# A change to a kernel

A Trainium2 kernel in raw Bass. Each change is traced through the code before it is run; then its result is given, and at the end why.

## The inputs

From the reference program:

~~~python
D_MODEL = 1024
BATCH = 1
SEQ = 256
DEPTH = 2
GRID_W = 64
CTX_LEN = 256
EPS = 1e-6
N_MOD = 6
HEAD_DIM = 64
N_Q_HEADS = 8
N_KV_HEADS = 2
Q_PER_KV = N_Q_HEADS // N_KV_HEADS
WINDOW = 128
ATTN_BLOCK = 128
BAND = 3 * ATTN_BLOCK
ROPE_BASE = 10000.0
FNET_GROUPS = 4
FNET_GROUP_DIM = 128
FNET_WIDTH = FNET_GROUPS * FNET_GROUP_DIM
HYENA_WIDTH = 512
HYENA_ORDER = 2
SHORT_CONV = 3
FILTER_EMB = 33
FILTER_BANDS = (FILTER_EMB - 1) // 2
FILTER_HIDDEN = 64
DECAY_TARGET = 1e-2
FAST_DECAY_PCT = 0.3
SLOW_DECAY_PCT = 1.5
ATTN_WIDTH = N_Q_HEADS * HEAD_DIM
KV_WIDTH = N_KV_HEADS * HEAD_DIM
N_BRANCHES = 3
Q_OFF = 0
K_OFF = Q_OFF + ATTN_WIDTH
V_OFF = K_OFF + KV_WIDTH
F_OFF = V_OFF + KV_WIDTH
H_OFF = F_OFF + FNET_WIDTH
G_OFF = H_OFF + (HYENA_ORDER + 1) * HYENA_WIDTH
IN_WIDTH = G_OFF + N_BRANCHES * D_MODEL
N_EXPERTS = 16
N_GROUPS = 4
EXPERTS_PER_GROUP = N_EXPERTS // N_GROUPS
TOP_K = 2
EXPERT_FF = 1024
EXPERT_BLOCK = 128
~~~

The reference program's inputs, by name, type and shape:

~~~text
x: float32 [1, 256, 1024]
c: float32 [1, 1024]
ctx: float32 [1, 256, 1024]
c_ctx: float32 [1024]
w_mod: float32 [2, 1024, 6144]
b_mod: float32 [2, 6144]
norm_mix: float32 [2, 1024]
norm_ffn: float32 [2, 1024]
w_in: float32 [2, 1024, 5888]
attn_sink: float32 [2, 8]
conv_w: float32 [2, 3, 1536]
conv_b: float32 [2, 1536]
filt_w1: float32 [2, 33, 64]
filt_b1: float32 [2, 64]
filt_freq: float32 [2, 64]
filt_w2: float32 [2, 64, 64]
filt_b2: float32 [2, 64]
filt_w3: float32 [2, 64, 2048]
hyena_bias: float32 [2, 2, 512]
w_branch_attn: float32 [2, 512, 1024]
w_branch_fnet: float32 [2, 512, 1024]
w_branch_hyena: float32 [2, 512, 1024]
w_out: float32 [2, 1024, 1024]
w_router: float32 [1024, 16]
b_router: float32 [16]
w_exp_gate: float32 [2, 16, 1024, 1024]
w_exp_up: float32 [2, 16, 1024, 1024]
w_exp_down: float32 [2, 16, 1024, 1024]
norm_final: float32 [1024]
~~~

## The kernel

This version passes the check below. Parts that the changes do not touch are left out, as marked.

~~~python
from contextlib import ExitStack
import concourse.bass as bass
from concourse import mybir
F32 = mybir.dt.float32
F32R = mybir.dt.float32r
I32 = mybir.dt.int32
ALU = mybir.AluOpType
ACT = mybir.ActivationFunctionType
AX = mybir.AxisListType
P = 128
D = 1024
KB = D // P
SEQ = 256
DEPTH = 2
# ... lines 15 to 20 left out
CH = 512
# ... lines 22 to 41 left out
C_EXP = C_MASK + 2 * 512
C_END = C_EXP + 64
# ... lines 44 to 49 stand in the diff
    return NH // NKV * g + (j ^ g)
def plan_jobs(l):
    T = tokens_of(l)
    S = list(range(len(T) // 2))
# ... lines 54 to 65 stand in the diff
        job("dve", "in", l, "kv", tb)
    for tb in T:
        job("act", "in", l, "f", tb)
    for tb in range(4):
        job("act", "kT", l, tb)
    for tb in T:
        job("act", "qT", l, tb)
    for s in S:
        for g in range(5):
            if g < 4:
                job("act", "fp", l, s, g)
# ... lines 77 to 95 left out
    for tb in T:
# ... lines 97 to 104 left out
    for tb in T:
        for half in range(2):
# ... lines 107 to 133 left out
def hybrid_kernel(nc, A, out):
# ... lines 135 to 144 left out
    DONE = {n: i + 1 for i, n in enumerate(order)}
    TAKEN, seen = {}, {"act": 0, "dve": 0}
    for n in order:
        seen[taker[n]] += 1
        TAKEN[n] = seen[taker[n]]
# ... lines 150 to 169 left out
        for key, _, _ in mix[n_mix:until]:
# ... lines 171 to 180 left out
    with ctx:
        def sb(name, shape, dt=F32):
            return ctx.enter_context(nc.sbuf_tensor(name, shape, dt))
        def sem(name):
            return ctx.enter_context(nc.semaphore(name))
# ... lines 186 to 191 left out
        hT = sb("hT", [P, KB, 512])
        work_at = -(-nc.sbuf_base // 32) * 32
        work = sb("work", [P, 8192])
        mixed_at = -(-nc.sbuf_base // 32) * 32
        mixed = sb("mixed", [P, 7168])
# ... lines 197 to 213 left out
        made_spectra = [spectra, mixed[:, 0:5120].rearrange("p (o b n) -> p o b n", o=2, b=5)]
# ... lines 215 to 221 left out
        w3 = [mixed[:, at:at + 1024].rearrange("p (o n) -> p o n", o=2) for at in (0, 6144)]
        decay = [t.rearrange("p (i n) -> p i n", i=2) for t in (mixed[:, 1024:2048], work[:, 6144:7168])]
# ... lines 224 to 230 stand in the diff
        B_bc = work[:, 2048:4096].rearrange("p (s n) -> p s n", s=2)
        G_bc = work[:, 4096:6144].rearrange("p (s n) -> p s n", s=2)
        hrow = work[:, 6144:8192].rearrange("p (i n) -> p i n", i=2)
        h2row = [hrow[:, 0, :], hrow[:, 1, :], mixed[:, 4096:5120], mixed[:, 5120:6144]]
        four = work[:, 0:1280]
        P_buf = work[:, 0:3120].rearrange("p (i g n) -> p i g n", i=3, g=2)
        PT = work[:, 3120:5168].rearrange("p (i g k n) -> p i g k n", i=2, g=2, k=4)
        inv_sum = work[:, 5632:6144].rearrange("p (i g n) -> p i g n", i=2, g=2)
        stage = work[:, 0:3072].rearrange("p (i j n) -> p i j n", i=2, j=3)
        Yspec = work[:, 0:4096].rearrange("p (s b n) -> p s b n", s=2, b=4)
        hy_tmp = work[:, 4096:5120].rearrange("p (i n) -> p i n", i=2)
        rope_tmp = work[:, 4096:5120].rearrange("p (i n) -> p i n", i=2)
        krow = work[:, 5120:5632].rearrange("p (t n) -> p t n", t=4)
        conv_w = [mixed[:, at:at + 2048].rearrange("p (j n) -> p j n", j=4) for at in (5120, 3072)]
        qrow = work[:, 6144:8192].rearrange("p (t n) -> p t n", t=4)
        got_a = lent(0, 4096).rearrange("p (i n) -> p i n", i=4)
        got_b = lent(4096, 4096).rearrange("p (i n) -> p i n", i=4)
# ... lines 248 to 257 left out
        hexp = mixed[:, 5120:6144].rearrange("p (i n) -> p i n", i=2)
# ... lines 259 to 299 left out
        w_tok = sb("w_tok", [P, 2, 4])
# ... lines 301 to 308 left out
        x_dram = nc.dram_tensor("x_dram", (P * 2, D), F32, kind="Internal").ap()
# ... lines 310 to 327 left out
        mm_done = sem("mm_done")
        act_took = sem("act_took")
        dve_took = sem("dve_took")
# ... lines 331 to 335 left out
        ab_loaded = sem("ab_loaded")
        g_loaded = sem("g_loaded")
        squared = sem("squared")
        scaled = sem("scaled")
        var_ready = sem("var_ready")
        root_ready = sem("root_ready")
        rows_ready = sem("rows_ready")
        filt_loaded = [sem(f"filt_loaded{i}") for i in range(DEPTH)]
        taps_loaded = [sem(f"taps_loaded{i}") for i in range(DEPTH)]
        four_loaded = sem("four_loaded")
        bias_loaded = sem("bias_loaded")
        sin_in = sem("sin_in")
        spec_stored = [sem(f"spec_stored{i}") for i in range(2)]
        spec_loaded = sem("spec_loaded")
        x_loaded = sem("x_loaded")
        x_stored = sem("x_stored")
        split_hi = sem("split_hi")
        split_lo = sem("split_lo")
        split_used = sem("split_used")
        hT_high = sem("hT_high")
        mT_high = sem("mT_high")
# ... lines 357 to 393 left out
        got_loaded = [sem(f"got_loaded{i}") for i in range(4)]
        got_ready = sem("got_ready")
        combined = sem("combined")
# ... lines 397 to 399 left out
        over = [{n: sem(f"over{l}_{n}") for n in ("w", "idx", "xs", "xt", "xe", "gu", "s", "h", "ht", "he", "d", "ys",
                                                  "st", "got", "pace")} for l in range(DEPTH)]
        ctx.enter_context(nc.allow_non_contiguous_dma(reason="small vectors laid along the partitions"))
# ... lines 403 to 409 stand in the diff
            at = 2048 if g else 4608
            return mixed[:, at:at + CH], mixed[:, at + CH:at + 2 * CH]
# ... lines 412 to 463 left out
        def _(sp):
            owner = [None] * N_RAW
            def wait_place(i):
                if owner[i] is not None:
                    sp.wait_ge(owner[i][0], owner[i][1])
            def conv_weights(l, c):
                if c == 2:
                    sp.wait_ge(conv_done, 3 * T_BEFORE[l] + len(tokens_of(l)))
                w, loaded = conv_w[c % 2], convw_loaded[c % 2]
                sp.dma_start(w[:, 0:3, :], A["conv_w"][l, :, c * HY:(c + 1) * HY].partition_broadcast(P)).then_inc(loaded, 16)
                sp.dma_start(w[:, 3, :], A["conv_b"][l, c * HY:(c + 1) * HY].partition_broadcast(P)).then_inc(loaded, 16)
            def conv_rows(l, c, s):
                i = 3 * T_BEFORE[l] + c * len(tokens_of(l)) + 2 * s
                for b in range(2):
                    sp.wait_ge(hp_stored[b], 16 * (i // 2 + 1))
                for tt in range(2):
                    if i >= 2:
                        sp.wait_ge(conv_done, i - 1)
                    for j in range(3):
                        r = tt * P + j
                        sp.dma_start(stage[:, i % 2, j, :], hp_dram[2 * l + s, r:r + P, c * HY:(c + 1) * HY])\
                            .then_inc(stage_loaded[i % 2], 16)
                    i += 1
            for dst, src in filter_weights(0):
                sp.dma_start(dst, src).then_inc(filt_loaded[0], 16)
            for u in range(KB):
                dst, loaded, _ = unit_at(u)
                sp.dma_start(dst, unit_src(u)).then_inc(loaded, 16)
                if u == 1:
                    for to, w in tap_weights(0):
                        sp.dma_start(to, w).then_inc(taps_loaded[0], 16)
                if u == 3:
                    sp.dma_start(const[:, :], A["k_const"]).then_inc(const_loaded, 16)
            owner[3] = (unit_used, 1)
            n = 0
            for l in range(DEPTH):
                until = layer_start[l + 1] if l + 1 < DEPTH else len(mix)
                while n < until:
                    key, src, last = mix[n]
# ... lines 503 to 508 left out
                    for half in range(2):
                        wait_place(2 * s + half)
                        part = slice(half * k2, (half + 1) * k2)
                        sp.dma_start(dst[:, part, :], src[:, part, :]).then_inc(slot_loaded[2 * s + half], 16)
# ... lines 513 to 516 left out
                    if key[0] == "in":
                        seqs = range(len(tokens_of(l)) // 2)
                        if key[2] == "x1":
                            sp.wait_ge(mm_done, DONE[("hT", l, 0, 0, 0)])
                            if l == 0:
                                sp.wait_ge(mod_stored, 64)
                                sp.wait_ge(zero_stored, 64)
                            conv_weights(l, 0)
                            for o in range(2):
                                sp.wait_ge(spec_stored[o], 16 * (l + 1))
# ... lines 527 to 535 left out
                def load(e, p):
                    i = position(e, p) % N_RAW
                    if isinstance(e, int) and e == 0 and p < N_RAW:
                        wait_place(i)
                        if i // 2 == 2:
                            sp.wait_ge(mm_done, DONE[("o", l, 1, tokens_of(l)[-1])])
                    else:
                        sp.wait_ge(lo_done, ready_at(e, p) + (l * PER_LAYER - N_RAW))
# ... lines 544 to 559 left out
                with sp.If(busiest > P):
# ... lines 561 to 573 left out
                    sp.wait_ge(o["d"], NE * OVER_BLOCKS[l])
            sp.wait_ge(final_ready, 1)
            sp.dma_start(out[0, 0:P, :], final_rows[:, 0, :]).then_inc(out_stored, 16)
            sp.wait_ge(final_ready, 2)
            sp.dma_start(out[0, P:2 * P, :], final_rows[:, 1, :]).then_inc(out_stored, 16)
            sp.wait_ge(out_stored, 32)
        @block.gpsimd
        def _(pool):
            def rows_of(l, j):
                return mod_dram[l, :, j, :].partition_broadcast(P)
# ... lines 584 to 627 left out
            pool.dma_start(B_bc, rows_of(0, 0)).then_inc(ab_loaded, 16)
            pool.dma_start(A_bc, rows_of(0, 1)).then_inc(ab_loaded, 16)
            def store_spectra(l):
                for o in range(2):
                    pool.wait_ge(dve_took, TAKEN[("fk", l, o, 4)])
                    pool.dma_start(spec_dram[l, :, o * 5 * HY:(o + 1) * 5 * HY],
                                   made_spectra[l][:, o, :, :].rearrange("p b n -> p (b n)")).then_inc(spec_stored[o], 16)
            store_spectra(0)
# ... lines 636 to 644 stand in the diff
                    pool.wait_ge(spec_stored[o], 16 * (l + 1))
                pool.dma_start(spectra.rearrange("p o b n -> p (o b n)"), spec_dram[l]).then_inc(spec_loaded, 16)
                u0, u1 = UNITS_BEFORE[l + 1], UNITS_BEFORE[l + 2]
                pool.wait_ge(mm_done, DONE[("qT", l, T[-1])])
                load_unit(l, u0)
                pool.wait_ge(mm_done, DONE[("fy", l, len(T) // 2 - 1, 3)])
                pool.dma_start(hy_bias, A["hyena_bias"][l].partition_broadcast(P)).then_inc(bias_loaded, 16)
                pool.wait_ge(mm_done, DONE[("pv", l, T[-1], NH // NKV - 1)])
                bias_rows(u0 // KB)
                pool.wait_ge(y_ready, 2 * (T_BEFORE[l] + len(T)))
                pool.wait_ge(mm_done, DONE[("c", l, 1, len(T) // 2 - 1, 1)])
                if l:
                    pool.dma_start(G_bc, rows_of(l, 2)).then_inc(g_loaded, 16)
                for u in range(u0 + 1, u1):
# ... lines 659 to 661 left out
                    if u > u0 + KB and u % KB == 3:
                        pool.wait_ge(mod_stored, 64 * (u // KB))
                        bias_rows(u // KB)
                        if l == 0 and u // KB == 2:
                            pool.dma_start(G_bc, rows_of(l, 2)).then_inc(g_loaded, 16)
                pool.wait_ge(mm_done, DONE[("g", l, 2, 1, T[-1])])
# ... lines 668 to 674 left out
                pool.dma_start(B_bc, rows_of(l, 3)).then_inc(ab_loaded, 16)
                pool.dma_start(A_bc, rows_of(l, 4)).then_inc(ab_loaded, 16)
                for k, tb in enumerate(T):
                    if k == len(T) - 1:
                        pool.wait_ge(dve_took, TAKEN[("o", l, 1, T[-1])])
                        pool.dma_start(G_bc, rows_of(l, 5)).then_inc(g_loaded, 16)
                    pool.wait_ge(rows_ready, ROWS_AT[l, 1] + k + 1)
                    pool.dma_start(h2_of[l][tb * P:(tb + 1) * P, :], h2row[k]).then_inc(h2_stored[k % 2], 16)
# ... lines 683 to 687 left out
                pool.wait_ge(scattered, 16 * 2 * (T_BEFORE[l] + len(T)))
# ... lines 689 to 693 left out
                for b in range(2):
                    pool.wait_ge(h2_stored[b], 16 * (T_BEFORE[l] + len(T)) // 2)
                if l + 1 < DEPTH:
                    pool.wait_ge(dve_took, TAKEN[("tot", l)])
# ... lines 698 to 716 left out
                pool.wait_ge(dve_took, TAKEN[("tot", l)])
# ... lines 718 to 737 left out
                for k, tb in enumerate(T):
                    for i2, got in ((0, got_a), (1, got_b)):
                        pool.indirect_dma_start(got[:, k, :], None, ys_dram[:, :],
                                                bass.IndirectOffsetOnAxis(ap=idx_tok[:, i2, tb:tb + 1], axis=0),
                                                bounds_check=P * NE - 1, oob_is_err=False).then_inc(got_loaded[k], 16)
                with pool.If(busiest > P):
                    for k, tb in enumerate(T):
                        pool.wait_ge(got_loaded[k], 32 * (l + 1))
                        for i2, got in ((0, got_a), (1, got_b)):
                            pool.indirect_dma_start(got[:, k, :], None, ys_over[l][:, :],
                                                    bass.IndirectOffsetOnAxis(ap=idx_beyond[:, i2, tb:tb + 1], axis=0),
                                                    bounds_check=P * m_over - 1, oob_is_err=False).then_inc(o["got"], 16)
                    pool.wait_ge(o["got"], 32 * len(T))
# ... lines 751 to 756 stand in the diff
                    store_spectra(l + 1)
                    pool.wait_ge(x_stored, 32)
            pool.dma_start(final_w, A["norm_final"].partition_broadcast(P)).then_inc(final_loaded, 16)
            pool.wait_ge(final_loaded, 16)
        @block.scalar
        def _(act):
            took = [0]
            def take(name):
                assert taker[name] == "act" and TAKEN[name] == took[0] + 1, name
                took[0] += 1
                act.wait_ge(mm_done, DONE[name])
                return bank[(DONE[name] - 1) % N_BANK]
            act.dma_start(c_raw[:, 0, :], A["c"].rearrange("o (p k) -> p (o k)", p=P)).then_inc(c_loaded, 16)
            act.dma_start(c_raw[:, 1, :], A["c_ctx"].rearrange("(p k) -> p k", p=P)).then_inc(c_loaded, 16)
            for i, name in enumerate(("filt_b1", "filt_freq", "filt_b2")):
                for rows in (slice(0, 64), slice(64, P)):
                    act.dma_start(fcol[rows, :, i], A[name].rearrange("l h -> h l")).then_inc(fcol_loaded, 16)
            act.wait_ge(c_loaded, 32)
            nc.scalar.activation(c_act[:, :, :], c_raw[:, :, :].rearrange("p s k -> p k s"), ACT.Silu).then_inc(c_ready, 1)
# ... lines 776 to 788 stand in the diff
                nc.scalar.activation(stat[:, 2, at:at + nt], stat[:, 1, at:at + nt], ACT.Sqrt).then_inc(root_ready, 1)
            def split_high(key):
                c = SPLIT_NO[key]
                s, v = slot_at[key]
                for q in range(4):
# ... lines 794 to 796 left out
                    elif key[0] == "o" and key[2] == 1:
                        T = tokens_of(key[1])
                        act.wait_ge(dve_took, TAKEN[("b", key[1], 2, 1, T[min(q, len(T) - 1)])])
                    else:
                        if q < 3:
                            act.wait_ge(split_used, 3 * (c - 1) + q + 1)
                        else:
                            act.wait_ge(mm_done, DONE[SPLIT[c - 1][1]])
                    cols, n = quarter(key, q)
                    nc.scalar.activation(high_of(key, q)[:, 0:n], ring[:, cols], ACT.Copy).then_inc(split_hi, 1)
                    yield
            def high_parts(l, tb, half, name, out_sem):
                act.wait_ge(mm_done, DONE[name])
# ... lines 810 to 821 left out
            def filter_step(l, g):
# ... lines 823 to 826 left out
                if g in (2, 4):
                    o = g // 4
                    for tt in range(2):
                        act.wait_ge(dve_took, TAKEN[("f3", l, o, 1, tt)])
                        if o:
                            act.wait_ge(mm_done, DONE[("fn", l, 0)])
                        nc.scalar.activation(filt_abs[l][:, tt, :], filt_pm[l][:, 1, tt, :], ACT.Abs).then_inc(diff_abs, 1)
            for kind, *what in OPENING:
                if kind == "filter":
# ... lines 836 to 854 stand in the diff
                for c, name in enumerate(("v", "x1", "x2")):
                    ahead = split_high(("in", l, ("x1", "x2", "q")[c]))
                    begin, end = (len(T) - 1, len(T)) if c == 0 else (0, len(T) // 2)
                    for k, tb in enumerate(T):
                        if k == begin:
                            for _ in range(3):
                                next(ahead)
                        if k == end:
                            next(ahead)
# ... lines 864 to 869 left out
                        act.dma_start(hp_dram[2 * l + tb // 2, r:r + P, c * HY:(c + 1) * HY], hstage[:, i % 2, :])\
                            .then_inc(hp_stored[i % 2], 16)
# ... lines 872 to 877 stand in the diff
                ahead = split_high(("g", l, 0, 0))
                for _ in range(3):
                    next(ahead)
                act.wait_ge(conv_done, 3 * T_BEFORE[l] + 2 * len(T))
                for k, tb in enumerate(T):
                    if k == len(T) // 2:
                        next(ahead)
# ... lines 885 to 923 left out
                for br in range(3):
                    for n in range(2):
# ... lines 926 to 928 left out
                        if br and n == 0:
                            act.wait_ge(dve_took, TAKEN[("b", l, br - 1, 1, T[-1])])
# ... lines 931 to 934 left out
                        if n == 0:
                            w = len(T) * P
                            if br:
                                act.wait_ge(mm_done, DONE[("b", l, br - 1, 1, T[-1])])
                            else:
                                act.wait_ge(act_took, TAKEN[("yhT", l, T[-1])])
                                act.wait_ge(dve_took, TAKEN[("pv", l, T[-1], NH // NKV - 1)])
# ... lines 942 to 948 left out
                for tb in T:
                    for half in range(2):
                        high_parts(l, tb, half, ("mT", l, tb, half), mT_high)
                    for _ in range(4 // len(T)):
# ... lines 953 to 959 stand in the diff
                    if k >= 2:
# ... lines 961 to 964 left out
                act.wait_ge(act_took, TAKEN[("r", l, T[-1])])
# ... lines 966 to 968 left out
                def high(e, p):
# ... lines 970 to 976 left out
                    if isinstance(e, int) and ready_at(e, p) <= N_SPLIT:
                        act.wait_ge(dve_took, TAKEN[("o", l, 1, T[-1])])
# ... lines 979 to 1061 left out
        def _(dve):
            steps = [0]
            took = [0]
            def link(ins):
                steps[0] += 1
                ins.then_inc(dve_step, 1)
                dve.wait_ge(dve_step, steps[0])
# ... lines 1069 to 1073 left out
            def TT(o, a, b, op):
                return nc.vector.tensor_tensor(o, a, b, op)
# ... lines 1076 to 1107 left out
            def taps(l, o):
                if o:
                    dve.wait_ge(mm_done, DONE[("fk", l, 0, 4)])
                else:
                    dve.wait_ge(taps_loaded[l], 48)
                for sign in (1, 0):
                    for tt in range(2):
                        b = take(("f3", l, o, sign, tt))
                        TT(filt_pm[l][:, sign, tt, :], b[:, :], decay[l][:, tt, :], ALU.mult).then_inc(dve_took, 1)
                        dve.wait_ge(dve_took, took[0])
                for tt in range(2):
                    dve.wait_ge(diff_abs, 4 * l + 2 * o + tt + 1)
# ... lines 1120 to 1122 left out
                    TT(most_of, filt_pm[l][:, 0, tt, :], most_of, ALU.max).then_inc(abs_ready, 1)
            def tap_norm(l, o):
                b = take(("fn", l, o))
                nc.vector.reciprocal(rnorm[l], b[:, :]).then_inc(dve_took, 1)
                dve.wait_ge(dve_took, took[0])
            def tap_spectra(l, o):
                for k in range(5):
                    b = take(("fk", l, o, k))
                    TT(made_spectra[l][:, o, k, :], b[:, :], rnorm[l], ALU.mult).then_inc(dve_took, 1)
# ... lines 1132 to 1144 left out
            def inverse_rms(ph, at, nt, n=0):
                cols = slice(at, at + nt)
                s0, s1, s2, s3, s4 = (stat[:, i, cols] for i in range(5))
                dve.wait_ge(squared, SQUARES[ph] + at + nt)
                nc.vector.tensor_scalar(s1, s0, 1.0 / D, EPS, ALU.mult, ALU.add).then_inc(var_ready, 1)
                dve.wait_ge(root_ready, ROOTS[ph] + n + 1)
                link(nc.vector.reciprocal(s3, s2))
                link(TT(s4, s3, s3, ALU.mult))
                link(TT(s4, s4, s1, ALU.mult))
                link(nc.vector.tensor_scalar(s4, s4, -0.5, 1.5, ALU.mult, ALU.add))
                link(TT(s3, s3, s4, ALU.mult))
            def split_low(key):
                for q in range(4):
                    dve.wait_ge(split_hi, 4 * SPLIT_NO[key] + q + 1)
                    cols, n = quarter(key, q)
                    TT(m_lo[:, cols], ring[:, cols], high_of(key, q)[:, 0:n].bitcast(F32), ALU.subtract).then_inc(split_lo, 1)
                    yield
            link(nc.vector.memset(side[0:64, :], 1.0))
# ... lines 1163 to 1168 stand in the diff
            dve.wait_ge(small_loaded, N_SMALL)
            def low_parts(l, tb, half, name, lo, in_sem, v):
                b = take(name)
                dve.wait_ge(in_sem, v)
                TT(lo[:, tb, 4 * half:4 * half + 4, :], b[:, :].rearrange("p (k n) -> p k n", k=4),
                   hT_hi[:, 4 * half:4 * half + 4, tb * P:(tb + 1) * P].bitcast(F32), ALU.subtract).then_inc(dve_took, 1)
            def low_rows(l, tb):
                if l and tb < 2:
                    dve.wait_ge(x_stored, 16 * (tb + 1))
                for half in range(2):
                    low_parts(l, tb, half, ("hT", l, 0, tb, half), hT_lo, hT_high, 8 * l + 2 * tb + half + 1)
            def modulated(row, k, tb):
# ... lines 1181 to 1201 stand in the diff
                sin = rope[:, tb, 2 * j + 1, :].rearrange("p (a b i) -> p a b i", a=2, b=2)
                t0 = rope_tmp[:, 0, 0:w].rearrange("p (h d) -> p h d", h=nh)
# ... lines 1204 to 1217 left out
            for l in range(DEPTH):
                T = tokens_of(l)
                nt = len(T)
                def convolve(c):
                    i = 3 * T_BEFORE[l] + c * nt
                    dve.wait_ge(convw_loaded[c % 2], 32 * ((2 * l + c // 2 if c % 2 == 0 else l) + 1))
                    for tb in T:
# ... lines 1225 to 1228 left out
                        link(TT(zt, st[:, 0, :], st[:, 1, :], ALU.add))
                        link(TT(zt, zt, st[:, 2, :], ALU.add))
                        TT(zt, zt, conv_w[c % 2][:, 3, :], ALU.add).then_inc(conv_done, 1)
                        i += 1
# ... lines 1233 to 1251 stand in the diff
                        dve.wait_ge(mm_done, DONE[("hT", l, 0, 3, 1)])
                    if tb < 2:
# ... lines 1254 to 1260 left out
                for c, name in ((1, "q"), (2, "kv")):
                    conv = convolve(c)
                    low = split_low(("in", l, name))
# ... lines 1264 to 1269 left out
                low = split_low(("in", l, "f"))
# ... lines 1271 to 1289 left out
                dve.wait_ge(mm_done, DONE[("fy", l, nt // 2 - 1, 3)])
                link(nc.vector.tensor_scalar(minus_sink, sink[:, l, :], -1.0, None, ALU.mult))
                def heads_of(a, j):
                    step = head_of(1, j) - head_of(0, j)
                    return a[:, j:j + step + 1:step]
                def row_sums(i):
                    dve.wait_ge(exp_done, 2 * (pb + i + 1))
                    link(nc.vector.reciprocal(inv_row[:, i % 4, :], row_sum[:, i % 4, :]))
                    if i >= 2:
                        dve.wait_ge(mm_done, DONE[("pt", l, *pairs[i - 2], 1)])
                    TT(inv_sum[:, i % 2, :, :], ident.unsqueeze(1).broadcast_to([P, NKV, P]),
                       inv_row[:, i % 4, :].unsqueeze(2).broadcast_to([P, NKV, P]), ALU.mult).then_inc(sum_ready, 1)
                for i in range(len(pairs) + 3):
                    if i < len(pairs):
                        tb, j = pairs[i]
                        nk = 512 if tb < 2 else 256
                        if i >= 3:
                            dve.wait_ge(mm_done, DONE[("pt", l, *pairs[i - 3], 1)])
# ... lines 1308 to 1359 left out
                for br in range(3):
# ... lines 1361 to 1374 left out
                    low = split_low(("g", l, br + 1, 0) if br < 2 else ("o", l, 0))
                    for n in range(2):
# ... lines 1377 to 1381 left out
                        for tb in T:
# ... lines 1383 to 1387 left out
                            gb = gate_buf[:, tb, n * CH:(n + 1) * CH]
# ... lines 1389 to 1401 left out
                low = split_low(("o", l, 1))
# ... lines 1403 to 1499 left out
                def low(e, p):
# ... lines 1501 to 1515 left out
                def hidden(e):
# ... lines 1517 to 1520 left out
                    for n in range(2):
                        TT(hexp[:, n, :], bank[3 + 2 * n][:, :], silu[:, n, :], ALU.mult).then_inc(h_done, 1)
                def low_of(bk, hi, lo, half, par, made, out_sem, v):
# ... lines 1524 to 1561 left out
                dve.wait_ge(dve_took, TAKEN[("tot", l)])
# ... lines 1563 to 1574 left out
                if l + 1 < DEPTH:
# ... lines 1576 to 1578 left out
                    for g in range(1, 6):
                        filter_step(l + 1, g)
# ... lines 1581 to 1594 stand in the diff
            dve.wait_ge(final_loaded, 16)
            for tb in range(2):
# ... lines 1597 to 1599 left out
        def _(pe):
            at = [0]
            def begin(*name):
                i = at[0]
                assert order[i] == name, (order[i], name)
                if i >= N_BANK:
                    old = order[i - N_BANK]
                    pe.wait_ge(act_took if taker[old] == "act" else dve_took, TAKEN[old])
# ... lines 1608 to 1634 left out
            def taps(l, o):
                pe.wait_ge(hid_ready, l + 1)
                pe.wait_ge(taps_loaded[l], 48)
                for sign in (1, 0):
                    for tt in range(2):
                        b = begin("f3", l, o, sign, tt)
                        mm(b[:, :], hid[:, 3 - sign, tt * P:(tt + 1) * P], w3[l][:, o, :], True, True).then_inc(mm_done, 1)
# ... lines 1642 to 1679 left out
            for l in range(DEPTH):
# ... lines 1681 to 1683 left out
                def turn_row(p, k, tb, row):
                    pe.wait_ge(rows_ready, ROWS_AT[l, p] + k + 1)
                    for half in range(2):
                        b = begin("hT", l, p, tb, half)
                        turn(b, row[:, half * 512:(half + 1) * 512], 4).then_inc(mm_done, 1)
                def part_products(b, lo, tb, key, q, last):
                    hi = high_of(key, q)
                    cols, n = quarter(key, q)
                    c = n // 2
                    for k in range(2):
                        kk = 2 * q + k
                        th, tl = hT_hi[:, kk, tb * P:(tb + 1) * P], lo[:, tb, kk, :]
                        wh = hi[:, k * c:(k + 1) * c]
                        wl = m_lo[:, cols.start + k * c:cols.start + (k + 1) * c]
                        mm(b[:, 0:c], th, wh, kk == 0, False)
                        mm(b[:, 0:c], th, wl, False, False)
                        ins = mm(b[:, 0:c], tl, wh, False, kk == KB - 1)
                    if q == 3:
                        ins.then_inc(mm_done, 1)
                    elif last:
                        ins.then_inc(split_used, 1)
                def project(key, names, tbs, lo=hT_lo, ready=None):
                    n0 = 4 * SPLIT_NO[key]
                    if ready is None:
                        banks = [begin(*n) for n in names]
                        for q in range(4):
                            pe.wait_ge(split_lo, n0 + q + 1)
                            for b, tb in zip(banks, tbs):
                                part_products(b, lo, tb, key, q, tb == tbs[-1])
                            if key[0] == "g":
                                ride(l, key[2], "g", 4 * key[3] + q)
                        return
                    for name, tb in zip(names, tbs):
                        pe.wait_ge(dve_took, TAKEN[ready(tb)])
# ... lines 1718 to 1732 stand in the diff
                    turn(b, krow[:, tb, :], 1).then_inc(mm_done, 1)
                for tb in T:
                    pe.wait_ge(dve_took, TAKEN[("in", l, "q", tb)])
# ... lines 1736 to 1738 left out
                pe.wait_ge(act_took, TAKEN[("in", l, "f", T[-1])])
                for s in range(nt // 2):
                    for g in range(5):
# ... lines 1742 to 1747 left out
                        if g > 0:
                            pe.wait_ge(act_took, TAKEN[("fp", l, s, g - 1)])
# ... lines 1750 to 1756 left out
                pe.wait_ge(act_took, TAKEN[("qT", l, T[-1])])
                for i in range(len(pairs) + 3):
# ... lines 1759 to 1775 left out
                    if i >= 3:
                        tb, j = pairs[i - 3]
                        kb = range(4) if tb < 2 else range(2, 4)
                        pe.wait_ge(act_took, TAKEN[("pt", l, tb, j, 1)])
# ... lines 1780 to 1787 left out
                pe.wait_ge(conv_done, 3 * (T_BEFORE[l] + nt))
                for o in range(2):
                    for s in range(nt // 2):
                        if o:
                            pe.wait_ge(y_ready, 2 * T_BEFORE[l] + 2 * (s + 1))
# ... lines 1793 to 1966 left out
def _constants():
# ... lines 1968 to 1996 left out
    for half, pos in ((0, t // 64), (1, t % 64)):
# ... lines 1998 to 2015 left out
    tt = pos / f32(255)
# ... lines 2017 to 2046 left out
~~~

## The check

Each version is built for the chip and then run in the instruction-level simulator with its race detector on. The run must end, and the outputs must be finite and agree with the reference within bounds. A version can fail by a data race, a semaphore race, a deadlock, NaN or inf, wrong values, a read of memory that it has not written, or a refusal by the build. The simulator fills memory that was never written with NaN and refuses most reads of bytes that still belong to an earlier tile. The race detector takes semaphore waits and drains, with what follows from them, as order. Queue order serves between TensorE's matmuls and transposes, except in the row-tile case below; on another engine it does not order a compute instruction's write after an earlier compute instruction's read, whatever the distance. It also counts as data races, when nothing orders them, two engines on one PSUM bank and 32-partition quadrant, reads included; two matmuls from different row tiles of one tiling mode into one bank and quadrant; and two Pool instructions in which different Q7 cores both read or both write the same 16 partitions, the cores being counted from each operand's start partition. A wait on an engine's compute instruction covers its earlier compute instructions. Most reads of SBUF or PSUM bytes last written under another tensor's name are refused, padding included.

## Change 1, to the kernel above

~~~diff
--- before.py
+++ after.py
@@ -44,6 +44,16 @@
 FR0, FR1, FI0, FI1, FIZ, FRN = range(6)
 def tokens_of(l):
     return [0, 1, 2, 3] if l < DEPTH - 1 else [0, 1]
+def late_rows(l):
+    return [tb for tb in range(4) if tb not in tokens_of(l)]
+def first_chunk(l):
+    T = tokens_of(l)
+    out = [("row", 0), ("row", 1)]
+    for tb in T:
+        out.append(("v", tb))
+        if tb + 2 in T:
+            out.append(("row", tb + 2))
+    return out
 def head_pairs(l):
     return [(tb, j) for tb in tokens_of(l) for j in range(NH // NKV)]
 def head_of(g, j):
@@ -54,12 +64,18 @@
     out = []
     def job(who, *name):
         out.append((name, who))
-    for tb in range(4):
-        for half in range(2):
-            job("dve", "hT", l, 0, tb, half)
-    for c in ("v", "x1", "x2"):
+    for step in first_chunk(l):
+        if step[0] == "row":
+            for half in range(2):
+                job("dve", "hT", l, 0, step[1], half)
+        else:
+            job("act", "in", l, "v", step[1])
+    for c in ("x1", "x2"):
         for tb in T:
             job("act", "in", l, c, tb)
+        for tb in late_rows(l) if c == "x1" else ():
+            for half in range(2):
+                job("dve", "hT", l, 0, tb, half)
     for tb in T:
         job("dve", "in", l, "q", tb)
     for tb in range(4):
@@ -224,7 +240,7 @@
         feats = [mixed[0:33, 2304:2560], work[0:33, 7168:7424]]
         w1 = [mixed[0:33, 2048:2112], work[0:33, 7424:7488]]
         w2 = [mixed[0:64, 2112:2240], work[0:64, 7488:7616]]
-        rnorm = [mixed[:, 2560:3072], work[:, 0:512]]
+        rnorm = [mixed[:, 2560:3072], mixed[:, 5120:5632]]
         zero_i = mixed[:, 2240:2240 + ROWS_PER_PART].bitcast(I32)
         zeros = mixed[0:4, 5632:5632 + 3 * HY]
         A_bc = work[:, 0:2048].rearrange("p (s n) -> p s n", s=2)
@@ -403,7 +419,7 @@
         block = ctx.enter_context(nc.Block())
         T_BEFORE = [0, 4]
         SQUARES = [0, 4, 8, 12, 14]
-        ROOTS = [0, 1, 5, 6, 8]
+        ROOTS = [0, 1, 5, 7, 9]
         ROWS_AT = {(0, 0): 0, (0, 1): 4, (1, 0): 8, (1, 1): 12}
         N_SMALL = 16 * 4
         def group_stage(g):
@@ -636,9 +652,6 @@
             for l in range(DEPTH):
                 T = tokens_of(l)
                 Lb = NE * l
-                if l > 0:
-                    pool.dma_start(B_bc, rows_of(l, 0)).then_inc(ab_loaded, 16)
-                    pool.dma_start(A_bc, rows_of(l, 1)).then_inc(ab_loaded, 16)
                 pool.wait_ge(conv_done, 3 * (T_BEFORE[l] + len(T)))
                 pool.dma_start(four, A["k_four"]).then_inc(four_loaded, 16)
                 for o in range(2):
@@ -751,6 +764,8 @@
                 nc.gpsimd.tensor_tensor(pace, pace, pace, ALU.subtract).then_inc(got_ready, 1)
                 pool.wait_ge(got_ready, l + 1)
                 if l + 1 < DEPTH:
+                    pool.dma_start(B_bc, rows_of(l + 1, 0)).then_inc(ab_loaded, 16)
+                    pool.dma_start(A_bc, rows_of(l + 1, 1)).then_inc(ab_loaded, 16)
                     for tb in range(2):
                         pool.wait_ge(combined, tb + 1)
                         pool.dma_start(x_dram[tb * P:(tb + 1) * P, :], x[:, tb, :]).then_inc(x_stored, 16)
@@ -776,13 +791,12 @@
             def squares(ph, tbs, ready):
                 for k, tb in enumerate(tbs):
                     ready(k)
-                    dump = [hexp.rearrange("p i n -> p (i n)")] if ph == 2 else [hrow[:, i, :] for i in range(2)]
+                    dump = [hrow[:, i, :] for i in range(2)]
                     if k >= len(dump):
                         act.wait_ge(squared, SQUARES[ph] + k + 1 - len(dump))
                     nc.scalar.activation(dump[k % len(dump)], x[:, tb, :], ACT.Square,
                                          accum_out=stat[:, 0, k:k + 1]).then_inc(squared, 1)
-            def square_of(ph, k, tb):
-                out = h2row[k]
+            def square_of(ph, k, tb, out):
                 nc.scalar.activation(out, x[:, tb, :], ACT.Square, accum_out=stat[:, 0, k:k + 1]).then_inc(squared, 1)
             def root(ph, at, nt, n=0):
                 act.wait_ge(var_ready, ROOTS[ph] + n + 1)
@@ -836,19 +850,26 @@
                     filter_step(*what)
                     if what == [0, 4]:
                         squares(0, range(4), lambda k: act.wait_ge(x_loaded, 32))
+                        root(0, 0, 4)
                     if what == [0, 6]:
                         for _ in split_high(("in", 0, "v")):
                             pass
-            root(0, 0, 4)
             for l in range(DEPTH):
                 T = tokens_of(l)
                 Lb = NE * l
                 if l:
-                    squares(2 * l, range(4), lambda k: act.wait_ge(combined, T_BEFORE[l - 1] + k + 1))
-                    root(2 * l, 0, 4)
-                for tb in range(4):
+                    squares(2 * l, range(2), lambda k: act.wait_ge(combined, T_BEFORE[l - 1] + k + 1))
+                    root(2 * l, 0, 2)
+                def rows_high(tb):
                     for half in range(2):
                         high_parts(l, tb, half, ("hT", l, 0, tb, half), hT_high)
+                for tb in T:
+                    rows_high(tb)
+                for k, tb in enumerate(late_rows(l)):
+                    act.wait_ge(combined, T_BEFORE[l - 1] + tb + 1)
+                    square_of(2 * l, tb, tb, got_b[:, tb, :])
+                    if k:
+                        root(2 * l, tb - 1, 2, 1)
                 i = 3 * T_BEFORE[l]
                 if l == 0:
                     act.wait_ge(spec_stored[0], 16)
@@ -872,6 +893,9 @@
                         i += 1
                     for _ in ahead:
                         pass
+                    if c == 1:
+                        for tb in late_rows(l):
+                            rows_high(tb)
                 for name in ("kv", "f"):
                     for _ in split_high(("in", l, name)):
                         pass
@@ -953,7 +977,7 @@
                         next(ahead)
                 for k, tb in enumerate(T):
                     act.wait_ge(dve_took, TAKEN[("o", l, 1, tb)])
-                    square_of(2 * l + 1, k, tb)
+                    square_of(2 * l + 1, k, tb, h2row[k])
                     root(2 * l + 1, k, 1, k)
                     if k:
                         transposed(l, T[k - 1])
@@ -1163,6 +1187,8 @@
             link(nc.vector.memset(side[64:P, :], -1.0))
             for kind, *what in OPENING:
                 if kind == "filter":
+                    if what == [0, 5]:
+                        inverse_rms(0, 0, 4)
                     filter_step(*what)
                 elif kind == "group":
                     modulation(*what)
@@ -1181,21 +1207,36 @@
                 link(nc.vector.scalar_tensor_tensor(out=row, in0=x[:, tb, :], scalar=stat[:, 3, k:k + 1],
                                                     in1=A_bc[:, tb // 2, :], op0=ALU.mult, op1=ALU.mult))
                 TT(row, row, B_bc[:, tb // 2, :], ALU.add).then_inc(rows_ready, 1)
-            def norm(l):
+            def first_norm(l):
                 ph = 2 * l
-                inverse_rms(ph, 0, 4)
+                if l:
+                    inverse_rms(ph, 0, 2)
                 dve.wait_ge(ab_loaded, 32 * (ph + 1))
-                for tb in range(4):
+                T = tokens_of(l)
+                for tb in T:
                     if tb >= 2:
                         dve.wait_ge(mm_done, DONE[("hT", l, 0, tb - 2, 1)])
                     modulated(hrow[:, tb % 2, :], tb, tb)
                     if l == 0 and tb == 1:
                         for _ in split_low(("in", 0, "v")):
                             pass
-                    if tb >= 2:
-                        low_rows(l, tb - 2)
-                low_rows(l, 2)
-                low_rows(l, 3)
+                    if tb:
+                        low_rows(l, tb - 1)
+                low_rows(l, T[-1])
+            def late_norm(l):
+                inverse_rms(2 * l, 2, 2, 1)
+                for tb in late_rows(l):
+                    dve.wait_ge(mm_done, DONE[("hT", l, 0, tb - 2, 1)])
+                    modulated(hrow[:, tb % 2, :], tb, tb)
+            def combine(l, k, tb):
+                dve.wait_ge(got_loaded[k], 32 * (l + 1))
+                dve.wait_ge(scaled, T_BEFORE[l] + k + 1)
+                ga, gb = got_a[:, k, :], got_b[:, k, :]
+                link(nc.vector.scalar_tensor_tensor(out=gb, in0=gb, scalar=w_tok[:, 1, k:k + 1], in1=ga,
+                                                    op0=ALU.mult, op1=ALU.add))
+                link(TT(gb, gb, G_bc[:, tb // 2, :], ALU.mult))
+                TT(x[:, tb, :], x[:, tb, :], gb, ALU.add).then_inc(combined, 1)
+                dve.wait_ge(combined, T_BEFORE[l] + k + 1)
             def rotate(src, tb, nh, j, dst):
                 w = nh * HD
                 cos = rope[:, tb, 2 * j, :].unsqueeze(1).broadcast_to([P, nh, HD])
@@ -1233,19 +1274,27 @@
                         dve.wait_ge(conv_done, i)
                         yield
                 Lb = NE * l
-                norm(l)
+                first_norm(l)
+                for tb in late_rows(l):
+                    combine(l - 1, tb, tb)
                 conv = convolve(0)
                 low = split_low(("in", l, "x1"))
                 for _ in range(3):
                     next(low)
+                if late_rows(l):
+                    next(low)
+                    late_norm(l)
                 next(conv)
-                next(low)
+                if not late_rows(l):
+                    next(low)
                 next(conv)
                 low = split_low(("in", l, "x2"))
                 for _ in conv:
                     next(low)
                 for _ in low:
                     pass
+                for tb in late_rows(l):
+                    low_rows(l, tb)
                 def query(k, tb):
                     b = take(("in", l, "q", tb))
                     if k == 0:
@@ -1581,14 +1630,8 @@
                 dve.wait_ge(g_loaded, 16 * (2 * l + 2))
                 dve.wait_ge(got_ready, l + 1)
                 for k, tb in enumerate(T):
-                    dve.wait_ge(got_loaded[k], 32 * (l + 1))
-                    dve.wait_ge(scaled, T_BEFORE[l] + k + 1)
-                    ga, gb = got_a[:, k, :], got_b[:, k, :]
-                    link(nc.vector.scalar_tensor_tensor(out=gb, in0=gb, scalar=w_tok[:, 1, k:k + 1], in1=ga,
-                                                        op0=ALU.mult, op1=ALU.add))
-                    link(TT(gb, gb, G_bc[:, tb // 2, :], ALU.mult))
-                    TT(x[:, tb, :], x[:, tb, :], gb, ALU.add).then_inc(combined, 1)
-                    dve.wait_ge(combined, T_BEFORE[l] + k + 1)
+                    if l + 1 == DEPTH or tb not in late_rows(l + 1):
+                        combine(l, k, tb)
                 if l + 1 < DEPTH:
                     filter_step(l + 1, 6)
             inverse_rms(4, 0, 2)
@@ -1718,15 +1761,20 @@
                         b = begin(*name)
                         for q in range(4):
                             pe.wait_ge(split_lo, n0 + q + 1)
-                            part_products(b, lo, tb, key, q, tb == tbs[-1])
-                for tb in range(4):
-                    turn_row(0, tb, tb, hrow[:, tb % 2, :])
-                for c in ("v", "x1", "x2", "q", "kv", "f"):
+                            part_products(b, lo, tb, key, q, tb == T[-1])
+                for kind, tb in first_chunk(l):
+                    if kind == "row":
+                        turn_row(0, tb, tb, hrow[:, tb % 2, :])
+                    else:
+                        project(("in", l, "v"), [("in", l, "v", tb)], [tb], ready=lambda tb: ("hT", l, 0, tb, 1))
+                for c in ("x1", "x2", "q", "kv", "f"):
                     tbs = range(4) if c == "kv" else T
+                    if c == "kv":
+                        pe.wait_ge(dve_took, TAKEN[("hT", l, 0, 3, 1)])
+                    project(("in", l, c), [("in", l, c, tb) for tb in tbs], tbs)
                     if c == "x1":
-                        pe.wait_ge(dve_took, TAKEN[("hT", l, 0, 3, 1)])
-                    project(("in", l, c), [("in", l, c, tb) for tb in tbs], tbs,
-                            ready=(lambda tb: ("hT", l, 0, tb, 1)) if c == "v" else None)
+                        for tb in late_rows(l):
+                            turn_row(0, tb, tb, hrow[:, tb % 2, :])
                 for tb in range(4):
                     pe.wait_ge(dve_took, TAKEN[("in", l, "kv", tb)])
                     b = begin("kT", l, tb)
~~~

### Trace

1. The diff in order.
- `late_rows(l)`: `[]` for l=0, `[2, 3]` for l=1. `first_chunk(0)`: row0, row1, v0, row2, v1, row3, v2, v3. `first_chunk(1)`: row0, row1, v0, v1.
- `plan_jobs`: for l=1, the `hT` jobs of rows 2 and 3 follow x1.
- `rnorm[1]` moves to `mixed[:, 5120:5632]`.
- `ROOTS` becomes `[0, 1, 5, 7, 9]`.
- Pool: layer 1's `B_bc`/`A_bc` loads (`work[:, 0:4096]`, `ab_loaded`) move ahead of the final `x_dram` stores of layer 0.
- ACT: `squares` always dumps in `hrow`; `square_of` gets an output; `root(0, 0, 4)` moves into the opening; rows 2 and 3 of layer 1 are squared into `got_b` with a second root, before the v loop; their high parts come after c=1.
- DVE: phase 0's `inverse_rms` moves before filter step `[0, 5]`; `first_norm`, `late_norm` and `combine` are new, and rows 2 and 3 are combined inside layer 1.
- PE: rows and v projections interleave; late rows turn after x1; a `dve_took` wait moves to kv.

2. Counts of `var_ready` and `root_ready`. Phase 0 has one root, phase 1 has four, phase 2 now has two (n=0 and n=1), phase 3 has two. The starts are 0, 1, 5, 7, 9, so `ROOTS` agrees. For phase 2, n=0 waits for 6 and n=1 waits for 7.

3. Bank order in layer 0. Local positions are r0a 0, r0b 1, r1a 2, r1b 3, v0 4, r2a 5, r2b 6, v1 7, r3a 8, r3b 9, v2 10, v3 11. With seven banks (`N_BANK`), r3a needs r0b taken and v2 needs r1b taken. DVE takes both in `low_rows(0)` and `low_rows(1)`. The first job that needs a v taken is local 11, after r3. ACT performs `rows_high` for all four rows before its v loop, and no row turn waits for a v bank to be emptied. No cycle arises in layer 0 here.

4. Could layer 0's convolution loads overwrite `A_bc` while row 3 still reads it? `stage` is `work[:, 0:3072]` and `A_bc[:, 1, :]` is `work[:, 1024:2048]`. `conv_rows(0, 0, 0)` waits for `hp_stored` from v0 and v1. ACT issues those stores only after `rows_high(3)`, which waits for `mm_done` of row 3's turn, which waits for `rows_ready` 4. Row 3's modulation is therefore finished, and the chain closes the question.

5. The moved opening root: ACT does `squares(0, ...)` and then blocks in `root(0, 0, 4)` on `var_ready` 1. DVE raises it just before `filter_step(0, 5)`. Whether a group between steps 4 and 5 asks ACT for something rests on `OPENING`, which is left out; nothing printed shows a cycle.

6. `rnorm[1]` leaves `work[:, 0:512]`, which the earlier `A_bc` load would otherwise hit. Its new columns lie outside `made_spectra[1]` (0:5120) and `w3[1]` (6144:7168), but share columns with `hexp`. The final readers of `hexp` against `tap_norm(1, ...)` are in left-out lines, so this remains unsettled.

7. Now layer 1 on ACT, l=1, T=[0, 1]:
- `squares(2, range(2), ...)` waits for `combined` 1 and 2, which the shortened layer-0 loop supplies.
- `root(2, 0, 2)` waits for `var_ready` 6. DVE's `first_norm(1)` calls `inverse_rms(2, 0, 2)`, waits for `squared` 8+2=10 and supplies 6.
- `rows_high(0)` and `rows_high(1)` wait for the turns of rows 0 and 1, which follow `first_norm`.
- Late row 2: `act.wait_ge(combined, 3)` and a square. Late row 3: `act.wait_ge(combined, 4)` and a square, making `squared` 12.
- With k=1: `root(2*l, tb - 1, 2, 1)`, that is `root(2, 2, 2, 1)`, whose first line is `act.wait_ge(var_ready, ROOTS[ph] + n + 1)`, value 5+1+1=7.
- Only after this comes the loop over v, x1, x2, where `ahead = split_high(("in", l, ("x1", "x2", "q")[c]))` is created at c=0. `begin` is 1, so its first three quarters are issued at k=1. `end` is 2, which k never reaches, so the fourth is issued by `for _ in ahead: pass`.

8. The same stretch on DVE. `first_norm(1)` modulates rows 0 and 1 and takes their low parts. Then `combine(0, 2, 2)` and `combine(0, 3, 3)` raise `combined` to 3 and 4, releasing ACT's late squares. Next are `low = split_low(("in", l, "x1"))` and three `next(low)`. The first `next` executes `dve.wait_ge(split_hi, 4 * SPLIT_NO[key] + 0 + 1)`. A fourth `next(low)` follows under `if late_rows(l)`, and only then `late_norm(l)`, whose `inverse_rms(2, 2, 2, 1)` raises `var_ready` to 7.

9. Could another increment satisfy either wait? `split_hi` rises once per quarter in ACT order; all keys before layer-1 x1 contribute exactly `4 * SPLIT_NO`, one short of the wait. The x1 generator is first advanced inside ACT's c=0 loop, after the late root. `var_ready` is 6 after `first_norm(1)`; the printed source of the seventh is `late_norm`, in agreement with `ROOTS[3]` = 7. Each engine's waits block its later program instructions. ACT waits for DVE's seventh `var_ready`; DVE waits for ACT's first x1 `split_hi`. Neither can proceed, whatever the DMA timing.

10. Could the cycle depend on PE? PE can finish v0 and v1 for layer 1, but it raises `mm_done`, not `var_ready` or `split_hi`. Pool and SP raise neither. PE then stops in `project` for x1 on `split_lo`, a consequence of the cycle.

11. The remaining places: late rows' squares go into `got_b[:, tb, :]` after the `combined` increment that ends DVE's reads of that row, so that write is ordered. Whether `lent` places `got_a`/`got_b` or other buffers beneath layer 1's early writes is not printed. Stage loads overlapping `A_bc[:, 1, :]` before `late_norm` would be a concern in layer 1, but `late_norm` is never reached.

12. The ranking puts the layer-1 cycle first: ACT at `root(2, 2, 2, 1)` and DVE at `split_low(("in", 1, "x1"))`, certain on every schedule. The overlap doubts in steps 6 and 11 are only possible and rest on unseen lines. The forecast is that the run stops early in layer 1 with ACT, DVE and then PE waiting for ever.

Verdict before the run: it deadlocks (chance of passing: 3 in 100).

### Result

The version failed with a semaphore race.

~~~text
SemaphoreRace: DVE (I-5274) waits for semaphore $150 x_stored >= 16, which can be met by Pool (I-1166) (incremented it to 16) and also by Pool (I-1168) (incremented it to 32): on hardware the wait may pass after either.
~~~

## Trying a fix

In `low_rows(1, 0)` DVE waits for `x_stored` >= 16. Pool's two `x_dram` stores, I-1166 and I-1168, raise it to 16 and 32 with no completion wait between. The second is ordered after neither that wait nor the first completion. Formerly layer 1's `ab_loaded` increments followed `pool.wait_ge(x_stored, 32)`, so both stores preceded DVE's wait; the moved `B_bc`/`A_bc` loads removed that order. DVE can count both stores. Behind this stands the cycle of steps 7 to 9, which moving `late_norm` before the x1 splits breaks. Once it is reached, SP's `stage` loads, released by the v stores, also lack order after the late reads of `A_bc[:, 1, :]`; a wait on `rows_ready` supplies it.

~~~diff
--- before.py
+++ after.py
@@ -491,4 +491,5 @@
             def conv_rows(l, c, s):
                 i = 3 * T_BEFORE[l] + c * len(tokens_of(l)) + 2 * s
+                sp.wait_ge(rows_ready, ROWS_AT[l, 0] + 4)
                 for b in range(2):
                     sp.wait_ge(hp_stored[b], 16 * (i // 2 + 1))
@@ -1201,5 +1202,5 @@
             def low_rows(l, tb):
                 if l and tb < 2:
-                    dve.wait_ge(x_stored, 16 * (tb + 1))
+                    dve.wait_ge(x_stored, 32)
                 for half in range(2):
                     low_parts(l, tb, half, ("hT", l, 0, tb, half), hT_lo, hT_high, 8 * l + 2 * tb + half + 1)
@@ -1278,4 +1279,6 @@
                 for tb in late_rows(l):
                     combine(l - 1, tb, tb)
+                if late_rows(l):
+                    late_norm(l)
                 conv = convolve(0)
                 low = split_low(("in", l, "x1"))
@@ -1284,5 +1287,4 @@
                 if late_rows(l):
                     next(low)
-                    late_norm(l)
                 next(conv)
                 if not late_rows(l):
~~~

Both printed increments of `x_stored` are counted by 32, and `combined` 1 and 2 precede the wait. `late_norm` then needs only finished row turns and ACT's late squares, so `var_ready` reaches 7 before any x1 split. `rows_ready` 12 needs no `stage` load. The main risk is a left-out line: `lent` may place `got_b` under memory that layer 1 loads early, and `hexp` may still be read when `rnorm[1]` is written. Chance of passing: 57 in 100.

The patched version passed the check.

The check passes, but the patched version was not run on a chip. The wait for 32 cures the race; row 0's low parts now wait for both stores. Moving `late_norm` removes the traced cycle and gives up doing x1's low parts before it. The forecast's "needs only" omits ACT's `root_ready`. The claim on `stage` loads guesses at left-out lines 527 to 535, so no run proves SP's wait needed.

## Why change 1 failed

Two DMAs in flight may share one semaphore only if the waiter counts both, or if the uncounted increment is ordered after the wait or after the increments that the wait counted. The checker applies that rule. The Trainium skill's DMA page supports it for the chip: completion is not FIFO, and a later DMA's early completions can fill an earlier one's count.

Before the change, DVE's wait for `ab_loaded` 96 implied both stores, because Pool issued those loads only after `pool.wait_ge(x_stored, 32)`.

On a chip, DVE could pass while row 0's store is still reading `x`. Whether that does harm turns on what `hT_lo` shares with `x`, which is not printed.

The second fault is a cycle by the printed lines, though no run reported it: an engine that waits holds back its later instructions, so two engines must not each wait for what the other issues later.

The trace in hindsight. Step 8 went wrong: "`first_norm(1)` modulates rows 0 and 1 and takes their low parts." It never opened `low_rows`, whose first wait is on `x_stored`. Step 1 had noted that the loads "move ahead of the final `x_dram` stores of layer 0", yet no step asked what the old order had protected. Listing the increments of `x_stored` against its waits would have shown the race. Step 10 dismissed Pool after looking only at `var_ready` and `split_hi`.

The cycle of steps 7 to 9 agrees with the printed lines, but the run reported the race, whose wait stands earlier in DVE's program. Step 12 was therefore wrong to rank the cycle first, and the verdict named the wrong kind of failure. The patched version does not have it, because `late_norm` now comes before DVE's waits on x1's `split_hi`.

To carry over. When a change moves DMAs ahead of other DMAs on a queue, check every wait whose safety came from the old order. A wait for 16 on a semaphore that two in-flight DMAs each raise by 16 does not identify which one landed.
